# A change to a kernel

A Trainium2 kernel in raw Bass. Each change is traced through the code before it is run; then its result is given, and at the end why.

## The inputs

From the reference program:

~~~python
D_MODEL = 1024
BATCH = 1
SEQ = 256
DEPTH = 2
MLSTM_INNER = 2 * D_MODEL
MLSTM_HEADS = 4
MLSTM_HEAD_DIM = MLSTM_INNER // MLSTM_HEADS
MLSTM_CONV = 4
QKV_BLOCK = 4
MLSTM_CHUNK = 128
S5_GROUP = 16
S5_GROUPS = D_MODEL // S5_GROUP
S5_STATE = 64
S5_CHUNK = 128
DT_MIN = 0.001
DT_MAX = 0.1
D_FF = 2816
N_EXPERTS = 8
TOP_K = 2
N_EVEN = (DEPTH + 1) // 2
N_ODD = DEPTH // 2
DEEPNORM_ALPHA = (2 * DEPTH) ** 0.25
DEEPNORM_BETA = (8 * DEPTH) ** -0.25
LN_EPS = 1e-5
GRID_W = 64
CTX_LEN = 256
N_MIXERS = 3
EPS = 1e-6
ROPE_BASE = 10000.0
Q_BLOCK = 128
N_MOD = 6
MLA_HEADS = 8
MLA_NOPE = 128
MLA_ROPE = 64
MLA_V = 128
MLA_Q_RANK = 384
MLA_KV_RANK = 256
HG_HEADS = 8
HG_DK = D_MODEL // HG_HEADS
HG_DV = D_MODEL // HG_HEADS
HG_CHUNK = 64
DF_HEADS = 8
DF_DQK = D_MODEL // (2 * DF_HEADS)
DF_DV = 2 * DF_DQK
D_FF_2 = -(-(8 * D_MODEL) // (3 * 256)) * 256
N_MLA = (DEPTH + N_MIXERS - 1) // N_MIXERS
N_HG = (DEPTH + N_MIXERS - 2) // N_MIXERS
N_DF = DEPTH // N_MIXERS
def setup_inputs(seed=0):
    out = dict(first_inputs(seed))
    for name, value in second_inputs(seed + 1).items():
        if name != "x":
            out[name + "_2"] = value
    return out
def setup_inputs(seed=0):
    import zlib
    import numpy as np
    out = dict(_drawn_inputs(seed))
    spreads = {}
    factors = {'ada_b': 3.279,
     'ln_mix_g': 2.729,
     'ln_mix_b': 2.83,
     'ln_ffn_g': 2.924,
     'ln_ffn_b': 2.824,
     'mlstm_conv_b': 6.962,
     'mlstm_norm_w': 8.0,
     'mlstm_skip': 8.0,
     's5_lambda_re': 64.0,
     's5_lambda_im': 40.512,
     's5_b_re': 64.0,
     's5_b_im': 64.0,
     's5_c_re': 46.016,
     's5_c_im': 64.0,
     's5_log_dt': 55.424,
     's5_b_glu': 6.132,
     'norm1_w_2': 7.053,
     'norm2_w_2': 6.452,
     'mla_q_norm_w_2': 8.0,
     'mla_kv_norm_w_2': 8.0,
     'mla_qn_w_2': 8.0,
     'mla_qr_w_2': 8.0,
     'mla_kn_w_2': 8.0,
     'mla_kr_w_2': 8.0,
     'hg_o_norm_w_2': 27.082}
    for name, (base, spread) in spreads.items():
        noise = np.random.default_rng([zlib.crc32(name.encode()), seed]).standard_normal(out[name].shape)
        drawn = base * np.exp(spread * noise) if base else spread * noise
        out[name] = jnp.asarray(drawn.astype(out[name].dtype))
    for name, factor in factors.items():
        out[name] = (out[name] * factor).astype(out[name].dtype)
    return out
~~~

## The kernel

This version passes the check below. Parts that the changes do not touch are left out, as marked.

~~~python
from contextlib import ExitStack
import numpy as np
import concourse.bass as bass
from concourse import mybir
P = 128
F32 = mybir.dt.float32
ALU = mybir.AluOpType
ACT = mybir.ActivationFunctionType
AX = mybir.AxisListType
D = 1024
T = 256
DC = D // P
# ... lines 13 to 15 left out
DI = 2 * D
IC = DI // P
NH = 4
DH = DI // NH
HC = DH // P
# ... lines 21 to 34 left out
RING = 6
SLOT = 2048
NB = 4
BANK = 512
LEVELS = [64, 32, 16, 8, 4, 2, 1]
ADA_STAGES = {"a": (0, 6), "b": (6, 18), "c": (24, 24)}
def shape_constants():
    p = np.arange(P)
    parts = {}
    def put(name, a):
        full = np.zeros((P, a.shape[1]), np.float32)
        full[: a.shape[0]] = a
        parts[name] = full
    put("ident", np.eye(P))
    put("ones", np.ones((P, P)))
    put("block4", (p[:, None] // 4 == np.arange(32)[None]).astype(np.float32))
# ... lines 51 to 56 stand in the diff
    rows = T // 64
    row = np.repeat(np.arange(rows, dtype=np.float32), 64)
    col = np.tile(np.arange(64, dtype=np.float32), rows)
    inv = np.power(np.float32(10000.0), -np.arange(0, 32, 2, dtype=np.float32) / np.float32(32)).astype(np.float32)
    ar, ac = row[:, None] * inv, col[:, None] * inv
# ... lines 62 to 75 left out
    masks.append(np.eye(P, dtype=bool))
    put("levels", np.concatenate(masks, 1).astype(np.float32))
    put("earlier", (p[:, None] < p[None]).astype(np.float32))
    put("slots", np.tile(p[None], (P, 1)))
# ... lines 80 to 127 left out
ATTN_SEQ = attention_sequence()
TILES = [("ada_a", 12), ("m_in", 16), ("ada_b", 36), ("m_out", 8), ("ffn0", 3 * FSTEPS), ("ada_c", 48), ("glu", 8),
# ... lines 130 to 137 stand in the diff
        ("moe", 2 * FSTEPS * NE), ("ln3", 2), ("ctxT", 4), ("rms0", 1),
        ("mla_seq", len(MLA_SEQ)), ("rope", AH + 1), ("attn", len(ATTN_SEQ)), ("mla_o", 8), ("rms1", 1),
# ... lines 140 to 142 left out
def build_program(nc, w, const, out):
    _, cols = shape_constants()
    tile_of, job_of = reserve(TILES), reserve(JOBS)
    with ExitStack() as ctx:
        signals = {}
        def S(name):
            if name not in signals:
                signals[name] = ctx.enter_context(nc.semaphore(name))
            return signals[name]
        def sb(name, shape, scope=ctx):
            return scope.enter_context(nc.sbuf_tensor(name, shape, F32))
        loaded = [S(f"slot_loaded{i}") for i in range(RING)]
        tile_begun = S("tile_begun")
        bank_full = [S(f"bank_full{i}") for i in range(NB)]
        bank_out = [S(f"bank_out{i}") for i in range(NB)]
        psum = ctx.enter_context(nc.psum_tensor("psum", [P, 8, BANK], F32))
        ring = sb("ring", [P, RING, SLOT])
        cst = sb("cst", [P, const.shape[1] - 2 * P])
        prow = sb("prow", [P, 5, P])
        par = sb("par", [P, 5 * P])
        xT = sb("xT", [P, DC, T])
# ... lines 164 to 167 left out
        stat = sb("stat", [P, 2, T])
        zeros = sb("zeros", [P, P])
        router_w = sb("router_w", [P, DC, NE])
        one = sb("one", [P, 3])
        ln_eps, rms_eps = one[:, 1:2], one[:, 2:3]
        def c_(name):
            a, b = cols[name]
            return cst[:, a:b]
        ident, ones = c_("ident"), c_("ones")
# ... lines 177 to 180 left out
        def wait_tile(pe, t, it=None, per=0):
            pe.wait_ge(loaded[t % RING], val(16 * (t // RING + 1), it, 16 * (per // RING)))
        def wait_free(pe, j, it=None, per=0):
            if it is not None or j // NB > 0:
                pe.wait_ge(bank_out[j % NB], val(j // NB, it, per // NB))
        def wait_full(eng, j, it=None, per=0):
            eng.wait_ge(bank_full[j % NB], val(j // NB + 1, it, per // NB))
        def full(ins, j):
            ins.then_inc(bank_full[j % NB], 1)
        def out_of(ins, j):
            ins.then_inc(bank_out[j % NB], 1)
        def wait_out(eng, j, it=None, per=0):
            eng.wait_ge(bank_out[j % NB], val(j // NB + 1, it, per // NB))
        def bank(j):
            return psum[:, j % NB, :]
# ... lines 196 to 248 left out
        def col(name, k=0, n=1):
            a = prow_at[name] + k
            return par[:, a:a + n]
        act_in = sb("act_in", [P, DC, T])
        first = ctx.enter_context(ExitStack())
        xm = sb("xm", [P, IC, T + 4], first)
        zs = sb("zs", [P, IC, T], first)
        work = ExitStack()
        xc = sb("xc", [P, IC, T], work)
        qk = sb("qk", [P, IC, 2, T], work)
        vbuf = sb("vbuf", [P, 2, DI], work)
        bd = sb("bd", [P, 3, IC, P], work)
        qkv_small = sb("qkv_small", [P, 3, IC, 4], work)
        wgates = sb("wgates", [P, 3 * IC, 2 * NH], work)
# ... lines 263 to 270 stand in the diff
        nm = bd[:, 0].rearrange("p c o -> p (c o)").rearrange("p (h k t) -> p h k t", h=NH, k=2)
# ... lines 272 to 277 stand in the diff
        hid = zs[:, 0:4].rearrange("p (b a) t -> p b a t", a=2)
        sil = zs[:, 4:8].rearrange("p (b a) t -> p b a t", a=2)
# ... lines 280 to 379 left out
        def _(sp):
            def load(t, width, shape, src, it=None, per=0):
                if it is not None or t >= RING:
                    sp.wait_ge(tile_begun, val(t - RING + 2, it, per))
# ... lines 384 to 386 left out
                sp.dma_start(dst, src).then_inc(loaded[t % RING], 16)
            def load_cols(t, mat, n0, n, k0=0, kc=DC, it=None, per=0):
                src = mat[k0 * P:(k0 + kc) * P].rearrange("(c p) n -> p c n", p=P)[:, :, bass.ds(n0, n)]
                load(t, kc * n, [("p (c n) -> p c n", dict(c=kc))], src, it, per)
# ... lines 391 to 415 left out
            def stage_prep():
                sp.dma_start(cst[:], const[:, 0:cst.shape[1]]).then_inc(S("params_in"), 16)
# ... lines 418 to 421 left out
                for i, name in enumerate(("mlstm_wq", "mlstm_wk", "mlstm_wv")):
                    src = w[name][0].rearrange("(c n) i o -> (n i) c o", n=32)
                    sp.dma_start(qkv_small[:, i], src).then_inc(S("mlstm_small_in"), 16)
                sp.dma_start(wgates[:], w["mlstm_w_gates"][0].rearrange("(c p) g -> p c g", p=P)
                             ).then_inc(S("mlstm_small_in"), 16)
            def stage_ada0():
                ada(tile_of["ada_a"], w["ada_w"][0], 0, 12)
            def stage_mlstm():
                t0 = tile_of["m_in"]
                for j in range(16):
                    load_cols(t0 + j, w["mlstm_w_in"][0], 256 * j, 256)
                ada(tile_of["ada_b"], w["ada_w"][0], 12 * 256, 12)
# ... lines 434 to 440 stand in the diff
            def stage_s5():
                sp.dma_start(order_[:], const[:, cst.shape[1]:].rearrange("p (i s) -> p i s", i=2)
# ... lines 443 to 445 left out
                t0, glu = tile_of["glu"], w["s5_w_glu"][0]
# ... lines 447 to 478 left out
            def stage_ffn2():
                t0 = tile_of["ffn2"]
# ... lines 481 to 485 left out
                for i in range(12):
                    k0 = 4 * (i % 6)
# ... lines 488 to 518 left out
        def _(pe):
            def mm_pair(t, j, src, kc=DC, start=True, stop_=True, it=None, per_t=0, per_j=0, width=256):
# ... lines 521 to 523 left out
                for n in range(2):
                    for k in range(kc):
# ... lines 526 to 528 left out
                        if n == 0 and k == 0:
                            last.then_inc(tile_begun, 1)
                full(last, j)
            def stats(j, src, n, width=T, rows=P):
                wait_free(pe, j)
                for k in range(n):
                    last = pe.matmul(bank(j)[0:rows, 0:width], ones[0:rows, 0:rows], src(k), start=k == 0, stop=k == n - 1)
                full(last, j)
# ... lines 537 to 543 left out
            def ada_columns(stage, s, n):
                pe.wait_ge(S("mod_rows_out"), ADA_STAGES[stage][0] + s + 1)
# ... lines 546 to 551 left out
            def ada_step(stage, s, who, n):
# ... lines 553 to 562 left out
                for k in range(DC):
# ... lines 564 to 567 left out
                    if k in (0, DC - 1):
                        last.then_inc(tile_begun, 1)
# ... lines 570 to 576 left out
            def ffn(name, steps, ready):
                hid = ffn_bufs[name][0]
                t0, j0 = tile_of[name], job_of[name]
# ... lines 580 to 585 left out
                def down(t, i, it, last_step=False):
                    wait_tile(pe, t, it, 6)
                    wait_out(pe, j0 + 2 * i + 1, it, 4)
                    for n in range(DC):
                        for k in range(2):
                            last = pe.matmul(psum[:, NB + n // 2, (n % 2) * T:(n % 2 + 1) * T],
                                             ring[:, t % RING, k * D + n * P:k * D + (n + 1) * P],
                                             hid[:, i % 2, k], start=False, stop=last_step and k == 1,
                                             skip_group_check=True)
                            if n == 0 and k == 0:
                                last.then_inc(tile_begun, 1)
# ... lines 597 to 604 left out
            def stage_prep():
                pe.wait_ge(S("params_in"), 16 * (1 + len(prow_dmas)))
                for g in range(5):
                    turn(job_of["params"] + g, [prow[:, g, :]])
                pe.wait_ge(S("x_in"), 16)
                for g in range(4):
                    turn(job_of["xT"] + g, [xtok[:, a, (2 * g + d) * P:(2 * g + d + 1) * P]
                                            for d in range(2) for a in range(2)])
# ... lines 613 to 624 stand in the diff
                    wait_free(pe, j)
# ... lines 626 to 654 stand in the diff
                wait_free(pe, j)
                pe.wait_ge(S("gate_rows_ready"), 1)
                for a in range(2):
                    last = pe.matmul(bank(j)[:, a * NH:(a + 1) * NH], gate_rows[0:NH, 4, a * P:(a + 1) * P],
                                     ident[0:NH, 0:NH], start=True, stop=True)
                full(last, j)
                for h in range(NH):
                    j = job_of["m_rows"] + h
# ... lines 663 to 676 stand in the diff
                    for s in range(2):
                        for c in range(HC):
# ... lines 679 to 684 stand in the diff
                    wait_out(pe, job_of["m_v"] + 7)
                    for g in range(2):
                        wait_free(pe, j + 2 + g)
                        for e in range(2):
                            for s in range(2):
                                at = h * DH + (2 * g + e) * P
# ... lines 691 to 718 stand in the diff
                layer_norm(1)
            def stage_s5():
# ... lines 721 to 757 left out
            def stage_moe():
# ... lines 759 to 766 left out
                for g in range(4):
                    a, c0 = g // 2, 4 * (g % 2)
# ... lines 769 to 803 left out
                def experts(gathered):
                    t0, j0 = tile_of["moe"], job_of["moe"]
# ... lines 806 to 813 left out
                    def gate_or_up(t, j, u, it):
                        wait_tile(pe, t, it, per_t)
                        wait_free(pe, j, it, per_j)
                        for n in range(2):
                            for k in range(DC):
# ... lines 819 to 823 left out
                                if n == 0 and k == 0:
                                    last.then_inc(tile_begun, 1)
                        full(last, j)
                    def down(t, u, it):
# ... lines 828 to 830 left out
                        for k in range(2):
                            if gathered:
                                for n in range(2):
# ... lines 834 to 837 left out
                                    if n == 0 and k == 0:
                                        last.then_inc(tile_begun, 1)
                            else:
                                for n in range(DC):
# ... lines 842 to 844 left out
                                    if n == 0 and k == 0:
                                        last.then_inc(tile_begun, 1)
# ... lines 847 to 970 left out
            def stage_ffn2():
                rms2(1, [lambda k: rms_sq2[:, k, 0:T], lambda k: rms_sq2[:, k, T:T2]])
                pe.wait_ge(S("a2_ready"), 2)
                t0, j0 = tile_of["ffn2"], job_of["ffn2"]
# ... lines 975 to 988 left out
                for i in range(12):
                    t, k0 = t0 + 22 + i, 4 * (i % 6)
# ... lines 991 to 1004 left out
            def stage_hg():
# ... lines 1006 to 1014 left out
                for i in range(8):
# ... lines 1016 to 1019 left out
                    for a in range(2):
                        tok = (2 * (i % 2) + a) * P
                        for k in range(DC):
                            last = pe.matmul(bank(j)[:, a * T:(a + 1) * T], a2[:, k, tok:tok + P],
                                             ring[:, t % RING, k * 256:(k + 1) * 256], start=k == 0, stop=k == DC - 1)
                            if i % 2 == 0 and a == 0 and k == 0:
                                last.then_inc(tile_begun, 1)
# ... lines 1027 to 1050 left out
                for h in range(AH):
                    for d in range(2):
                        last = pe.matmul(o_at(h), state[:, d, h, T:T + P], ework[:, d, h], start=False, stop=False,
                                         skip_group_check=True)
# ... lines 1055 to 1115 left out
        def _(act):
            def root(j, dst, src, n, eps):
                wait_full(act, j)
                out_of(act.activation(dst, src, ACT.Sqrt, bias=eps[0:dst.shape[0]], scale=1.0 / n), j)
            def layer_norm(i):
                wait_out(act, job_of[f"ln{i}"])
                act.activation(sqr[:], res[:], ACT.Square).then_inc(S("ln_sq_ready"), 1)
                j = job_of[f"ln{i}"] + 1
                root(j, stat[:, 0], bank(j)[:, 0:T], D, ln_eps)
            def mod_rows_out(stage, s):
                act.wait_ge(tile_begun, tile_of[f"ada_{stage}"] + 2 * s + 2)
                act.activation(mod_rows, psum[:, 6, :], ACT.Copy).then_inc(S("mod_rows_out"), 1)
# ... lines 1128 to 1140 left out
            def stage_prep():
                wait_out(act, job_of["params"] + 4)
# ... lines 1143 to 1148 left out
            def stage_mlstm():
# ... lines 1150 to 1157 left out
                for c in range(IC):
                    act.wait_ge(S("conv_sum_ready"), c + 1)
                    act.activation(xc[:, c], xc[:, c], ACT.Silu, bias=col("mlstm_conv_b", c)).then_inc(S("conv_ready"), 1)
                    if c >= 2:
                        j = job_of["m_qk"] + c - 2
                        wait_full(act, j)
                        out_of(act.activation(qk[:, c - 2], bank(j).rearrange("p (a t) -> p a t", a=2), ACT.Copy), j)
                    if c % 2 and c >= 3:
                        mod_rows_out("b", c // 2 - 1)
                for c in range(IC - 2, IC):
                    j = job_of["m_qk"] + c
# ... lines 1169 to 1183 stand in the diff
                act.activation(gate_rows[0:NH, 6], gate_rows[0:NH, 6], ACT.Exp, scale=-1.0).then_inc(S("gate_rows_ready"), 1)
                for h in range(NH):
# ... lines 1186 to 1200 stand in the diff
                act.wait_ge(S("theta_ready"), 1)
                act.activation(sv[:, 3], sv[:, 3], ACT.Exp)
# ... lines 1203 to 1221 left out
            def stage_s5():
# ... lines 1223 to 1227 left out
                for i in range(4):
# ... lines 1229 to 1232 left out
                    for n in range(2):
                        last = act.activation(sil[:, i % 2, n], bank(j)[:, n * T:(n + 1) * T], ACT.Sigmoid,
                                              bias=col("s5_b_glu", DC + 2 * i + n))
                    out_of(last, j)
                layer_norm(2)
            def stage_moe():
# ... lines 1239 to 1254 left out
                def experts(gathered):
                    n_cols = SLOTS if gathered else T
                    def outputs(e, it):
                        act.wait_ge(S("hidden_free"), val(2 + FSTEPS * (e + 1), it, PAIR_STEPS))
                        act.activation(ye[:, 0:BANK], psum[:, NB, :], ACT.Copy)
                        act.activation(ye[:, BANK:D], psum[:, NB + 1, :], ACT.Copy).then_inc(S("ye_ready"), 1)
# ... lines 1261 to 1407 left out
        def _(dve):
# ... lines 1409 to 1413 left out
            def ada(count, l, c0, c1, at, n):
                dve.wait_ge(S("mods_full"), count)
                bias = col(f"ada_b{l}", c0, c1 - c0)[:, :, None].broadcast_to([P, c1 - c0, n])
# ... lines 1417 to 1453 left out
            def ffn_residual(m):
# ... lines 1455 to 1458 left out
                dve.scalar_tensor_tensor(res[:], xT[:], ALPHA, res[:], ALU.mult, ALU.add).then_inc(S("ln_sum_ready"), 1)
            def stage_prep():
# ... lines 1461 to 1466 left out
                for g in range(5):
                    j = job_of["params"] + g
                    wait_full(dve, j)
                    out_of(dve.tensor_copy(par[:, g * P:(g + 1) * P], bank(j)[:, 0:P]), j)
                for g in range(4):
# ... lines 1472 to 1477 stand in the diff
                    for c in range(IC):
# ... lines 1479 to 1484 stand in the diff
                modulate(0, 0, "mlstm_in_ready")
                for c in range(IC):
                    wait_out(dve, job_of["m_in"] + c // 2)
                    dve.tensor_scalar(xc[:, c], xm[:, c, 1:1 + T], col("conv_w", c), None, ALU.mult)
                    for k in range(1, CONV):
                        dve.drain()
# ... lines 1491 to 1507 stand in the diff
                dve.tensor_tensor_scan(g[0:NH, 3], g[0:NH, 7], g[0:NH, 1], 0.0, ALU.mult, ALU.add)
                dve.drain()
                dve.tensor_tensor(g[0:NH, 4], g[0:NH, 0], g[0:NH, 3], ALU.subtract)
                dve.drain()
                dve.tensor_tensor_scan(g[0:NH, 5], g[0:NH, 4], g[0:NH, 4], 0.0, ALU.max, ALU.max)
                dve.drain()
                dve.tensor_tensor(g[0:NH, 6], g[0:NH, 3], g[0:NH, 5], ALU.add)
                dve.tensor_scalar(g[0:NH, 5], g[0:NH, 5], -1.0, None, ALU.mult).then_inc(S("m_sum_ready"), 1)
                j = job_of["m_cT"]
                wait_full(dve, j)
                out_of(dve.tensor_copy(cT, bank(j)[:, 0:2 * NH].rearrange("p (s h) -> p s h", s=2)), j)
                wait_out(dve, job_of["m_qk"] + IC - 1)
                for h in range(NH):
# ... lines 1521 to 1540 stand in the diff
                    out_of(dve.scalar_tensor_tensor(recip_[:, 0], bank(j + 1)[:, 0:T], -1.0, recip_[:, 0],
                                                    ALU.mult, ALU.max), j + 1)
                    dve.drain()
                    dve.reciprocal(recip_[:, 1], recip_[:, 0])
                    dve.drain()
                    for g in range(2):
                        wait_full(dve, j + 2 + g)
# ... lines 1548 to 1574 stand in the diff
                    for n in range(2):
                        last = dve.tensor_scalar(res[:, 2 * g + n], bank(j)[:, n * T:(n + 1) * T],
                                                 mod1[:, 0, 16 + 2 * g + n, 0:1], None, ALU.mult)
                    out_of(last, j)
                dve.drain()
                dve.scalar_tensor_tensor(res[:], xT[:], ALPHA, res[:], ALU.mult, ALU.add).then_inc(S("ln_sum_ready"), 1)
# ... lines 1581 to 1629 left out
            def stage_s5():
# ... lines 1631 to 1643 left out
                def pair(c, i):
# ... lines 1645 to 1647 left out
                    dve.wait_ge(bank_full[j % NB], c + (j // NB + 1))
# ... lines 1649 to 1711 left out
                dve.scalar_tensor_tensor(res[:], xT[:], ALPHA, res[:], ALU.mult, ALU.add).then_inc(S("ln_sum_ready"), 1)
# ... lines 1713 to 1887 left out
            def stage_ffn2():
# ... lines 1889 to 1899 left out
                for half in range(2):
                    dve.wait_ge(S("ffn2_sum"), half + 1)
# ... lines 1902 to 1908 left out
            def stage_hg():
# ... lines 1910 to 1956 left out
                def att_out(n):
# ... lines 1958 to 1964 left out
                    else:
                        mask = c_("levels")[:, (lev - 1) * P:lev * P]
                        ins = dve.tensor_tensor(atts[n % 4], src, mask[:, None, :].broadcast_to([P, 4, P]), ALU.mult)
# ... lines 1968 to 2029 left out
        def _(pool):
            def bc(v, n):
                return v[:, :, None].broadcast_to([P, v.shape[1], n])
# ... lines 2033 to 2038 stand in the diff
            for i in range(2):
                step(bbar[:, i], bmat[:, i], bc(kr, SH), ALU.mult)
                step(btmp, bmat[:, 1 - i], bc(ki, SH), ALU.mult)
# ... lines 2042 to 2111 left out
def kernel(**inputs):
# ... lines 2113 to 2124 left out
    const = nc.dram_tensor("shape_constants", table.shape, F32, kind="ExternalInput").ap()
# ... lines 2126 to 2129 left out
~~~

## The check

Each version is built for the chip and then run in the instruction-level simulator with its race detector on. The run must end, and the outputs must be finite and agree with the reference within bounds. A version can fail by a data race, a semaphore race, a deadlock, NaN or inf, wrong values, a read of memory that it has not written, or a refusal by the build. The simulator fills memory that was never written with NaN and refuses most reads of bytes that still belong to an earlier tile.

## Change 1, to the kernel above

~~~diff
--- before.py
+++ after.py
@@ -51,6 +51,7 @@
     s = p[:, None, None] + P * np.arange(2)[None, :, None]
     put("causal", np.where(s <= np.arange(T)[None, None], 0.0, -1e30).reshape(P, 2 * T))
     put("partial", (p[:, None] % 32 == np.arange(2)[None]).astype(np.float32))
+    put("pick", (p[:, None] % 32 == np.arange(2 * NH)[None]).astype(np.float32))
     put("half", (p[:, None] // 64 == np.arange(2)[None]).astype(np.float32))
     put("parity", ((p[None] // SH) % 2 == p[:, None] // 64).astype(np.float32))
     put("before", np.tile((np.arange(NE)[None] < np.arange(NE)[:, None]).reshape(1, -1), (P, 1)))
@@ -130,8 +131,8 @@
          ("moe", 3 * FSTEPS * NE), ("mla_in", 3), ("mla_uq", 3), ("mla_ukv", 2), ("mla_o", 4),
          ("ffn2", 34), ("hg_z", 8), ("hg_q", 4), ("hg_i", 4), ("hg_g", 4), ("hg_o", 4),
          ("ffn3", 3 * FSTEPS)]
-JOBS = [("params", 5), ("xT", 4), ("m_in", 16), ("m_qk", 16), ("m_vT", 8), ("m_gates", 1),
-        ("m_fsel", 1), ("m_cT", 1), ("m_rows", NH), ("m_v", 8), ("m_head", 4 * NH), ("m_norm", 2 * NH),
+JOBS = [("params", 5), ("xT", 4), ("m_fold", 4), ("m_in", 16), ("m_qk", 16), ("m_fsel", 1),
+        ("m_v", 8), ("m_cT", 1), ("m_rows", NH), ("m_head", 4 * NH),
         ("m_out", 4), ("ln0", 2), ("ffn0", 2 * FSTEPS), ("ln1", 2), ("s_bT", 4), ("s_cT", 4),
         ("s_pair", NPAIR), ("glu", 8), ("ln2", 2), ("router", 1), ("u_tok", 4), ("gateT", 1),
         ("places", 1), ("gates", 4), ("scatterT", 4), ("gather", 16),
@@ -263,8 +264,10 @@
         work.close()
         order_ = sb("order", [P, 2, P], first)
         earlier, slots = order_[:, 0], order_[:, 1]
+        gate_w = wgates[:, 0:2 * IC].rearrange("p (k c) g -> p k c g", k=2)
+        gate_fold = act_in.rearrange("p c t -> p (c t)")[:, 0:12 * IC * NH].rearrange("p (k c g) -> p k c g", k=2, g=2 * NH)
+        lanes = act_in.rearrange("p c t -> p (c t)")[:, 4 * BANK - 4 * P:4 * BANK].rearrange("p (o m) -> p o m", o=4)
         mod_rows = stat.rearrange("p a t -> p (a t)")
-        vT = vbuf.rearrange("p a b -> p (a b)").rearrange("p (c t) -> p c t", t=T)
         xtok = zs.rearrange("p c t -> p (c t)")[:, 0:2 * D].rearrange("p (a d) -> p a d", a=2)
         hT = qk[:, :, 0, :]
         gate_rows = act_in
@@ -272,6 +275,9 @@
         decay = bd[:, 1, 0:4].rearrange("p c o -> p (c o)").rearrange("p (s t) -> p s t", s=2)
         scor = bd[:, 1, 4:12].rearrange("p c o -> p (c o)").rearrange("p (k s t) -> p k s t", k=2, s=2)
         recip_ = bd[:, 1, 12:16].rearrange("p c o -> p (c o)").rearrange("p (k t) -> p k t", k=2)
+        hsq = bd[:, 2, 0:8].rearrange("p c o -> p (c o)").rearrange("p (c t) -> p c t", t=T)
+        h_rstd = bd[:, 2, 8:12].rearrange("p c o -> p (c o)").rearrange("p (k t) -> p k t", k=2)
+        GATES, MEAN, VAR = NB, NB, NB + 1
         cT = small[:, 0:8].rearrange("p (s h) -> p s h", s=2)
         res = xm.rearrange("p c t -> p (c t)")[:, 0:DC * T].rearrange("p (c t) -> p c t", t=T)
         sqr = xm.rearrange("p c t -> p (c t)")[:, DC * T:2 * DC * T].rearrange("p (c t) -> p c t", t=T)
@@ -434,7 +440,7 @@
                 ada(tile_of["ada_b"] + 12, w["ada_w"][1], 0, 24)
                 t0 = tile_of["m_out"]
                 for j in range(8):
-                    load_cols(t0 + j, w["mlstm_w_out"][0], 256 * (j // 2), 256, k0=8 * (j % 2))
+                    load_cols(t0 + j, w["mlstm_w_out"][0], 256 * (j % 4), 256, k0=8 * (j // 4))
             def stage_ffn0():
                 w13 = w["ffn_w13"][0]
                 ffn(tile_of["ffn0"], w13[:, 0:FF], w13[:, FF:2 * FF], w["ffn_w2"][0])
@@ -613,12 +619,24 @@
             def stage_ada0():
                 for i in range(6):
                     ada_step("a", i, 0, 1)
+                    if i == 1:
+                        gate_weights()
                 ada_end("a", 1)
+            def gate_weights():
+                pe.wait_ge(S("lanes_ready"), 1)
+                pe.wait_ge(S("mlstm_small_in"), 64)
+                for o in range(4):
+                    j = job_of["m_fold"] + o
+                    wait_free(pe, j)
+                    full(pe.matmul(bank(j)[:, 0:6 * IC * NH], lanes[:, o], wgates.rearrange("p c g -> p (c g)"),
+                                   start=True, stop=True), j)
             def stage_mlstm():
                 pe.wait_ge(S("mlstm_in_ready"), 1)
                 for j in range(16):
                     mm_pair(tile_of["m_in"] + j, job_of["m_in"] + j, lambda k: act_in[:, k])
                 pe.wait_ge(S("block_diag_ready"), 3)
+                pe.wait_ge(S("gate_fold_ready"), 1)
+                pe.matmul(psum[:, GATES, 0:T], zeros[:], cst[:, 0:T], start=True, stop=False, skip_group_check=True)
                 for c in range(IC):
                     j = job_of["m_qk"] + c
                     pe.wait_ge(S("conv_ready"), c + 1)
@@ -626,29 +644,32 @@
                     for i in range(2):
                         last = pe.matmul(bank(j)[:, i * T:(i + 1) * T], bd[:, i, c], xc[:, c], start=True, stop=True)
                     full(last, j)
+                    if c % 4 == 3:
+                        for src, i in ((xc, 0), (xm, 2)):
+                            for k in range(c - 3, c + 1):
+                                g = 32 * (k % 4)
+                                last = pe.matmul(psum[g:g + 2 * NH, GATES, 0:T], gate_w[:, i // 2, k],
+                                                 src[:, k, 4 * (i // 2):4 * (i // 2) + T],
+                                                 start=False, stop=c == IC - 1 and i == 2, skip_group_check=True)
+                        if c == IC - 1:
+                            last.then_inc(S("gates_full"), 1)
                     if c % 2:
                         ada_step("b", c // 2, 0, 1)
-                for g in range(8):
-                    j = job_of["m_vT"] + g
-                    wait_free(pe, j)
-                    for i in range(2):
-                        last = pe.matmul(bank(j)[:, i * T:(i + 1) * T], bd[:, 2, 2 * g + i], xm[:, 2 * g + i, 4:4 + T],
-                                         start=True, stop=True)
-                    full(last, j)
-                j = job_of["m_gates"]
-                wait_free(pe, j)
-                wait_out(pe, job_of["m_qk"] + IC - 1)
-                wait_out(pe, job_of["m_vT"] + 7)
-                for i in range(3):
-                    for c in range(IC):
-                        src = vT[:, c] if i == 2 else qk[:, c, i]
-                        last = pe.matmul(bank(j)[0:8, 0:T], wgates[:, i * IC + c], src,
-                                         start=i == 0 and c == 0, stop=i == 2 and c == IC - 1)
-                full(last, j)
                 j = job_of["m_fsel"]
                 wait_free(pe, j)
-                wait_out(pe, job_of["m_gates"])
-                full(pe.matmul(bank(j)[0:NH, 0:T], ident[0:8, NH:2 * NH], gate_rows[0:8, 0], start=True, stop=True), j)
+                pe.wait_ge(S("gate_sums_ready"), 1)
+                for i in range(2):
+                    last = pe.matmul(bank(j)[0:NH, i * T:(i + 1) * T], c_("pick")[:, i * NH:(i + 1) * NH], gate_rows[:, 0],
+                                     start=True, stop=True)
+                full(last, j)
+                for g in range(8):
+                    a, c0 = g // 4, 4 * (g % 4)
+                    j = job_of["m_v"] + g
+                    wait_free(pe, j)
+                    for c in range(4):
+                        last = pe.matmul(bank(j)[:, c * P:(c + 1) * P], xm[:, c0 + c, 4 + a * P:4 + (a + 1) * P],
+                                         bd[:, 2, c0 + c], start=True, stop=True)
+                    full(last, j)
                 for i in range(2):
                     ada_step("b", 8 + i, 0, 1)
                 j = job_of["m_cT"]
@@ -663,14 +684,17 @@
                     wait_free(pe, j)
                     full(pe.matmul(bank(j), ident[0:NH, h:h + 1].broadcast_to([NH, P]),
                                    gate_rows[0:NH, 5:7].rearrange("p a t -> p (a t)"), start=True, stop=True), j)
-                for g in range(8):
-                    a, c0 = g // 4, 4 * (g % 4)
-                    j = job_of["m_v"] + g
-                    wait_free(pe, j)
-                    for c in range(4):
-                        last = pe.matmul(bank(j)[:, c * P:(c + 1) * P], xm[:, c0 + c, 4 + a * P:4 + (a + 1) * P],
-                                         bd[:, 2, c0 + c], start=True, stop=True)
-                    full(last, j)
+                def head_mean(h):
+                    wait_out(pe, job_of["m_head"] + 4 * h + 3)
+                    for k in range(HC):
+                        last = pe.matmul(psum[:, MEAN, 0:T], ones, hT[:, h * HC + k], start=k == 0, stop=k == HC - 1)
+                    last.then_inc(S("h_mean_full"), 1)
+                def head_var(h):
+                    pe.wait_ge(S("h_sq_ready"), h + 1)
+                    for k in range(HC):
+                        last = pe.matmul(psum[:, VAR, 0:T], ones, hsq[:, k], start=k == 0, stop=k == HC - 1)
+                    last.then_inc(S("h_var_full"), 1)
+                wait_out(pe, job_of["m_qk"] + IC - 1)
                 for h in range(NH):
                     j = job_of["m_head"] + 4 * h
                     wait_free(pe, j)
@@ -679,6 +703,8 @@
                             last = pe.matmul(bank(j)[:, s * T:(s + 1) * T], qk[:, h * HC + c, 1, s * P:(s + 1) * P],
                                              qk[:, h * HC + c, 0], start=c == 0, stop=c == HC - 1)
                     full(last, j)
+                    if h:
+                        head_mean(h - 1)
                     ada_step("b", 10 + 2 * h, 0, 1)
                     wait_out(pe, j)
                     stats(j + 1, lambda s: scor[:, h % 2, s], 2)
@@ -691,28 +717,30 @@
                                 last = pe.matmul(bank(j + 2 + g)[:, e * T:(e + 1) * T], vbuf[:, s, at:at + P],
                                                  scor[:, h % 2, s], start=s == 0, stop=s == 1)
                         full(last, j + 2 + g)
+                    if h:
+                        head_var(h - 1)
                     ada_step("b", 11 + 2 * h, 0, 1)
                 ada_end("b", 1)
-                for h in range(NH):
-                    j = job_of["m_norm"] + 2 * h
-                    wait_out(pe, job_of["m_head"] + 4 * h + 3)
-                    stats(j, lambda k: hT[:, h * HC + k], HC)
-                    pe.wait_ge(S("h_sq_ready"), h + 1)
-                    stats(j + 1, lambda k: vT[:, (h % 2) * HC + k], HC)
-                pe.wait_ge(S("h_out_ready"), 1)
-                for g in range(4):
-                    t, j = tile_of["m_out"] + 2 * g, job_of["m_out"] + g
-                    wait_tile(pe, t)
-                    wait_tile(pe, t + 1)
-                    wait_free(pe, j)
-                    for n in range(2):
-                        for k in range(IC):
-                            last = pe.matmul(bank(j)[:, n * T:(n + 1) * T],
-                                             ring[:, (t + k // 8) % RING, (k % 8) * 256 + n * P:(k % 8) * 256 + (n + 1) * P],
-                                             hT[:, k], start=k == 0, stop=k == IC - 1)
-                            if (n, k) in ((0, 0), (1, 8)):
-                                last.then_inc(tile_begun, 1)
-                    full(last, j)
+                head_mean(NH - 1)
+                for half in range(2):
+                    pe.wait_ge(S("h_out_ready"), 2 * half + 2)
+                    for g in range(4):
+                        t, j = tile_of["m_out"] + 4 * half + g, job_of["m_out"] + g
+                        wait_tile(pe, t)
+                        if half == 0:
+                            wait_free(pe, j)
+                        for n in range(2):
+                            for k in range(8):
+                                last = pe.matmul(bank(j)[:, n * T:(n + 1) * T],
+                                                 ring[:, t % RING, k * 256 + n * P:k * 256 + (n + 1) * P],
+                                                 hT[:, 8 * half + k], start=half == 0 and n == 0 and k == 0,
+                                                 stop=half == 1 and k == 7, skip_group_check=True)
+                                if n == 0 and k == 0:
+                                    last.then_inc(tile_begun, 1)
+                        if half == 1:
+                            full(last, j)
+                        elif g == 1:
+                            head_var(NH - 1)
                 layer_norm(0)
             def stage_ffn0():
                 ffn("ffn0", FSTEPS, lambda: pe.wait_ge(S("ffn0_in_ready"), 1))
@@ -1169,15 +1197,15 @@
                     wait_full(act, j)
                     out_of(act.activation(qk[:, c], bank(j).rearrange("p (a t) -> p a t", a=2), ACT.Copy), j)
                 mod_rows_out("b", 7)
-                for g in range(8):
-                    j = job_of["m_vT"] + g
-                    wait_full(act, j)
-                    out_of(act.activation(vT[:, 2 * g:2 * g + 2], bank(j).rearrange("p (a t) -> p a t", a=2), ACT.Copy), j)
                 wait_out(act, job_of["m_fsel"])
                 act.activation(gate_rows[0:NH, 2], gate_rows[0:NH, 2], ACT.Exp)
                 act.drain()
                 act.wait_ge(S("eps_ready"), 1)
                 act.activation(gate_rows[0:NH, 2], gate_rows[0:NH, 2], ACT.Ln, bias=one[0:NH, 0:1]).then_inc(S("ln_f_ready"), 1)
+                for g in range(4, 8):
+                    j = job_of["m_v"] + g
+                    wait_full(act, j)
+                    out_of(act.activation(vbuf[:, 1, (g - 4) * BANK:(g - 3) * BANK], bank(j), ACT.Copy), j)
                 for i in range(2):
                     mod_rows_out("b", 8 + i)
                 act.wait_ge(S("m_sum_ready"), 1)
@@ -1186,15 +1214,22 @@
                     for s in range(2):
                         act.wait_ge(S("decay_sum_ready"), 2 * h + s + 1)
                         act.activation(decay[:, s], decay[:, s], ACT.Exp, bias=cT[:, s, h:h + 1]).then_inc(S("decay_ready"), 1)
-                    for i in range(2):
-                        mod_rows_out("b", 10 + 2 * h + i)
-                for h in range(NH):
-                    wait_out(act, job_of["m_norm"] + 2 * h)
-                    act.activation(vT[:, (h % 2) * HC:(h % 2 + 1) * HC], hT[:, h * HC:(h + 1) * HC], ACT.Square
-                                   ).then_inc(S("h_sq_ready"), 1)
-                    j = job_of["m_norm"] + 2 * h + 1
-                    root(j, stat[:, h % 2], bank(j)[:, 0:T], DH, ln_eps)
+                    if h:
+                        head_squares(h - 1)
+                    mod_rows_out("b", 10 + 2 * h)
+                    if h:
+                        head_root(h - 1)
+                    mod_rows_out("b", 11 + 2 * h)
+                head_squares(NH - 1)
+                head_root(NH - 1)
                 layer_norm(0)
+            def head_squares(h):
+                act.wait_ge(S("h_centered"), h + 1)
+                act.activation(hsq, hT[:, h * HC:(h + 1) * HC], ACT.Square).then_inc(S("h_sq_ready"), 1)
+            def head_root(h):
+                act.wait_ge(S("h_var_full"), h + 1)
+                act.activation(h_rstd[:, h % 2], psum[:, VAR, 0:T], ACT.Sqrt, bias=ln_eps, scale=1.0 / DH
+                               ).then_inc(S("h_root_ready"), 1)
             def s5_exponentials():
                 act.wait_ge(S("s5_in"), 9 * 16)
                 act.activation(sv[:, 0], sv[:, 0], ACT.Exp).then_inc(S("dt_ready"), 1)
@@ -1472,6 +1507,10 @@
                     j = job_of["xT"] + g
                     wait_full(dve, j)
                     out_of(dve.tensor_copy(xT[:, 2 * g:2 * g + 2], bank(j).rearrange("p (a t) -> p a t", a=2)), j)
+                for o in range(4):
+                    last = dve.tensor_copy(lanes[:, o].rearrange("p (n i) -> p n i", i=4),
+                                           ident.rearrange("p (n o) -> p n o", o=4)[:, :, o:o + 1].broadcast_to([P, 32, 4]))
+                last.then_inc(S("lanes_ready"), 1)
                 dve.wait_ge(S("mlstm_small_in"), 64)
                 mask = c_("block4")[:, :, None].broadcast_to([P, 32, 4])
                 for i in range(3):
@@ -1479,6 +1518,19 @@
                         last = dve.tensor_tensor(bd[:, i, c].rearrange("p (n o) -> p n o", o=4),
                                                  qkv_small[:, i, c:c + 1].broadcast_to([P, 32, 4]), mask, ALU.mult)
                     last.then_inc(S("block_diag_ready"), 1)
+                qkv = qkv_small.rearrange("p i c o -> p (i c) o")
+                for o in range(4):
+                    j = job_of["m_fold"] + o
+                    wait_full(dve, j)
+                    out_of(dve.tensor_tensor(gate_fold[:, min(o, 1)],
+                                             bank(j)[:, 0:6 * IC * NH].rearrange("p (c g) -> p c g", g=2 * NH),
+                                             qkv[:, :, o:o + 1].broadcast_to([P, 3 * IC, 2 * NH]), ALU.mult), j)
+                    dve.drain()
+                    if o:
+                        dve.tensor_tensor(gate_fold[:, 0], gate_fold[:, 0], gate_fold[:, 1], ALU.add)
+                        dve.drain()
+                dve.tensor_tensor(gate_w[:, 0], gate_fold[:, 0, 0:IC], gate_fold[:, 0, IC:2 * IC], ALU.add)
+                dve.tensor_copy(gate_w[:, 1], gate_fold[:, 0, 2 * IC:3 * IC]).then_inc(S("gate_fold_ready"), 1)
             def stage_ada0():
                 ada(1, 0, 0, 24, 0, 1)
             def stage_mlstm():
@@ -1491,17 +1543,22 @@
                         last = dve.scalar_tensor_tensor(xc[:, c], xm[:, c, 1 + k:1 + k + T], col("conv_w", k * IC + c),
                                                         xc[:, c], ALU.mult, ALU.add)
                     last.then_inc(S("conv_sum_ready"), 1)
-                j = job_of["m_gates"]
-                wait_full(dve, j)
+                dve.wait_ge(S("gates_full"), 1)
                 g = gate_rows
-                out_of(dve.tensor_scalar(g[0:8, 0], bank(j)[0:8, 0:T], col("b_gates")[0:8], None, ALU.add), j)
+                dve.tensor_scalar(g[:, 0], psum[:, GATES, 0:T], col("b_gates"), None, ALU.add
+                                  ).then_inc(S("gate_sums_ready"), 1)
                 j = job_of["m_fsel"]
                 wait_full(dve, j)
-                f = bank(j)[0:NH, 0:T]
+                f = bank(j)[0:NH, T:2 * T]
+                dve.tensor_copy(g[0:NH, 0], bank(j)[0:NH, 0:T])
                 dve.tensor_scalar(g[0:NH, 1], f, 0.0, None, ALU.min)
                 dve.drain()
                 out_of(dve.scalar_tensor_tensor(g[0:NH, 2], g[0:NH, 1], 2.0, f, ALU.mult, ALU.subtract), j)
                 dve.memset(g[0:NH, 7], 1.0)
+                for v in range(4):
+                    j = job_of["m_v"] + v
+                    wait_full(dve, j)
+                    out_of(dve.tensor_copy(vbuf[:, 0, v * BANK:(v + 1) * BANK], bank(j)), j)
                 dve.wait_ge(S("ln_f_ready"), 1)
                 dve.tensor_tensor(g[0:NH, 1], g[0:NH, 1], g[0:NH, 2], ALU.subtract)
                 dve.drain()
@@ -1521,20 +1578,33 @@
                     j = job_of["m_rows"] + h
                     wait_full(dve, j)
                     out_of(dve.tensor_copy(nm[:, h], bank(j).rearrange("p (k t) -> p k t", k=2)), j)
-                for g in range(8):
-                    a, c0 = g // 4, 4 * (g % 4)
-                    j = job_of["m_v"] + g
-                    wait_full(dve, j)
-                    out_of(dve.tensor_copy(vbuf[:, a, c0 * P:(c0 + 4) * P], bank(j)), j)
                 causal = c_("causal").rearrange("p (s t) -> p s t", s=2)
-                for h in range(NH):
+                def decays(h):
                     for s in range(2):
                         dve.tensor_tensor(decay[:, s], nm[:, h, 0], causal[:, s], ALU.add).then_inc(S("decay_sum_ready"), 1)
+                def head_centre(h):
+                    dve.wait_ge(S("h_mean_full"), h + 1)
+                    hh = hT[:, h * HC:(h + 1) * HC]
+                    dve.scalar_tensor_tensor(hh, psum[:, MEAN:MEAN + 1, 0:T].broadcast_to([P, HC, T]), -1.0 / DH, hh,
+                                             ALU.mult, ALU.add).then_inc(S("h_centered"), 1)
+                def head_scale(h):
+                    hh, rstd = hT[:, h * HC:(h + 1) * HC], h_rstd[:, h % 2:h % 2 + 1]
+                    dve.wait_ge(S("h_root_ready"), h + 1)
+                    dve.reciprocal(rstd, rstd)
+                    dve.drain()
+                    dve.tensor_tensor(hh, hh, rstd.broadcast_to([P, HC, T]), ALU.mult)
+                    dve.wait_ge(S("skip_ready"), h + 1)
+                    dve.drain()
+                    dve.tensor_tensor(hh, hh, zs[:, h * HC:(h + 1) * HC], ALU.mult).then_inc(S("h_scaled"), 1)
+                decays(0)
+                for h in range(NH):
                     j = job_of["m_head"] + 4 * h
                     dve.wait_ge(S("decay_ready"), 2 * h + 2)
                     wait_full(dve, j)
                     out_of(dve.scalar_tensor_tensor(scor[:, h % 2], bank(j).rearrange("p (s t) -> p s t", s=2), DH ** -0.5,
                                                   decay[:], ALU.mult, ALU.mult), j)
+                    if h:
+                        head_centre(h - 1)
                     wait_full(dve, j + 1)
                     dve.tensor_tensor(recip_[:, 0], bank(j + 1)[:, 0:T], nm[:, h, 1], ALU.max)
                     dve.drain()
@@ -1548,27 +1618,14 @@
                         out_of(dve.tensor_tensor(hT[:, h * HC + 2 * g:h * HC + 2 * g + 2],
                                                bank(j + 2 + g).rearrange("p (a t) -> p a t", a=2),
                                                recip_[:, 1:2].broadcast_to([P, 2, T]), ALU.mult), j + 2 + g)
+                    if h + 1 < NH:
+                        decays(h + 1)
+                    if h:
+                        head_scale(h - 1)
+                head_centre(NH - 1)
                 ada(2, 0, 24, 48, 24, 1)
                 ada(2, 1, 0, 48, 48, 1)
-                for h in range(NH):
-                    j = job_of["m_norm"] + 2 * h
-                    wait_full(dve, j)
-                    hh = hT[:, h * HC:(h + 1) * HC]
-                    out_of(dve.scalar_tensor_tensor(hh, bank(j)[:, None, 0:T].broadcast_to([P, HC, T]), -1.0 / DH, hh,
-                                                  ALU.mult, ALU.add), j)
-                    wait_out(dve, j + 1)
-                    dve.reciprocal(stat[:, h % 2], stat[:, h % 2])
-                    dve.drain()
-                    dve.tensor_tensor(hh, hh, stat[:, h % 2:h % 2 + 1].broadcast_to([P, HC, T]), ALU.mult)
-                    dve.drain()
-                    for c in range(h * HC, (h + 1) * HC):
-                        dve.tensor_scalar(xc[:, c], xc[:, c], col("mlstm_skip", c), None, ALU.mult)
-                    dve.drain()
-                    for c in range(h * HC, (h + 1) * HC):
-                        dve.scalar_tensor_tensor(hT[:, c], hT[:, c], col("mlstm_norm_w", c), xc[:, c], ALU.mult, ALU.add)
-                    dve.drain()
-                    last = dve.tensor_tensor(hh, hh, zs[:, h * HC:(h + 1) * HC], ALU.mult)
-                last.then_inc(S("h_out_ready"), 1)
+                head_scale(NH - 1)
                 for g in range(4):
                     j = job_of["m_out"] + g
                     wait_full(dve, j)
@@ -2033,6 +2090,21 @@
             def step(*a):
                 pool.tensor_tensor(*a)
                 pool.drain()
+            pool.wait_ge(S("gates_full"), 1)
+            for h in range(NH):
+                for c in range(h * HC, (h + 1) * HC):
+                    pool.tensor_scalar(xc[:, c], xc[:, c], col("mlstm_skip", c), None, ALU.mult)
+                pool.drain()
+                hc = slice(h * HC, (h + 1) * HC)
+                pool.tensor_tensor(xc[:, hc], xc[:, hc], zs[:, hc], ALU.mult)
+                pool.drain()
+                for c in range(h * HC, (h + 1) * HC):
+                    last = pool.tensor_scalar(zs[:, c], zs[:, c], col("mlstm_norm_w", c), None, ALU.mult)
+                last.then_inc(S("skip_ready"), 1)
+            for h in range(NH):
+                hc = slice(h * HC, (h + 1) * HC)
+                pool.wait_ge(S("h_scaled"), h + 1)
+                pool.tensor_tensor(hT[:, hc], hT[:, hc], xc[:, hc], ALU.add).then_inc(S("h_out_ready"), 1)
             sn, kr, ki, cs = (sv[:, i] for i in (5, 10, 11, 12))
             pool.wait_ge(S("s5_params_ready"), 1)
             pool.wait_ge(S("s5_in"), 9 * 16)
~~~

### Trace

1. Hunks in order.
 - `pick` adds 8 constant columns.
 - JOBS gains `m_fold` 4, loses `m_vT`, `m_gates`, `m_norm`, and moves `m_v`.
 - New views: `gate_w` (in wgates), `gate_fold` and `lanes` (act_in), `hsq` and `h_rstd` (bd[:,2]); GATES=MEAN=bank 4, VAR=bank 5.
 - SP: `m_out` tiles become half-major.
 - PE: `gate_weights`, gate sums in bank 4, `m_fsel` on `pick`, `m_v` earlier, `head_mean`/`head_var`, split `m_out`.
 - ACT: half of `m_v`, squares and roots inside the head loop.
 - DVE: lanes, fold, gate sums, centre/scale.
 - Pool: skip and norm products, final add.

2. Job numbers: params 0-4, xT 5-8, m_fold 9-12, m_in 13-28, m_qk 29-44, m_fsel 45, m_v 46-53, m_cT 54, m_rows 55-58, m_head 59-74, m_out 75-78, ln0 79. The total to m_out falls from 92 to 79, so bank alignment shifts. The helpers use `j % NB` and `j // NB` with added periods, so printed code tolerates the shift. `reserve` and some loop bodies are left out.

3. Fold sizes. `gate_fold` takes 12*16*4=768 floats, `lanes` takes 1536..2047 of 2048: disjoint. The matmul width is 6*16*4=384, within 512, equal to wgates' 48*8. Algebra: lanes[p,4n+i]=ident[p,4n+o], so bank row 4n+i holds W[4n+o]. Multiplying by `qkv[:, :, o:o+1]` and summing over o gives the weight for input i. q and k parts add because both read xc; v keeps xm.

4. Could the fold deadlock in prep? PE finishes ada steps 0 and 1, then waits `lanes_ready` and 64 on `mlstm_small_in`. Three qkv DMAs plus wgates make exactly 64, issued in SP's prep. DVE increments `lanes_ready` before its own waits on m_fold. Job 9 needs job 5 out, done by DVE's xT loop. DVE overwrites wgates only after `wait_full` of job 12, when all four reads are complete. Drains separate the dependent fold operations.

5. Gate accumulation. The zeros matmul has `start=True` on all 128 partitions of bank 4, clearing bits in four quadrants, then writing zeros. With c=3, k=0..3 writes partitions 0,32,64,96, eight rows each; the Trainium skill's TensorE page permits output starts at those four column tiles. The last trip c=15 uses k=12..15. xc chunk 15 is covered by `conv_ready` 16; xm chunks are covered through DVE's wait on m_in. The rows between groups are zero from the first matmul, not NaN. Who writes `zeros`, and what PE wait orders it, is left out.

6. Is the bias harmful on extra rows? `col("b_gates")` now spans 128 partitions and `pick` sums p%32. This needs zeros in rows 32-39 and so on. The prow fill is left out. However, prep already turns the entire `prow[:, g, :]` and copies all of it to par, so prow must be readable; its padding value cannot be settled further here.

7. m_fsel: two starts in one bank at disjoint columns; clearing bits does not erase the first result, and neither accumulates later. PE waits `gate_sums_ready`; DVE overwrites g[0:NH,0] only after `wait_full`, so PE's read is finished. Input gates come from columns 0:T, forget from T:2T.

8. Removed waits on qk and vT: the gate sums no longer read either. Scores do, and `wait_out(pe, job_of["m_qk"] + IC - 1)` stands before them. m_v jobs 46-49 leave by DVE and 50-53 by ACT; job 50 waits for 46, through 53 for 49, and m_cT/m_rows wait for 50-53. Thus increments of one bank semaphore stay ordered, and vbuf is complete at `wait_out(pe, job_of["m_v"] + 7)`.

9. bd reuse. hsq occupies 8*128=1024=4*256 floats and h_rstd 512. ACT writes them after `wait_full` on m_v 53, so PE has finished bd[:,2]. decay, scor, recip_ lie in bd[:,1].

10. Head loop, h=1. ACT: exp(1), squares(0), mod rows 12, root(0), mod rows 13. DVE: scor(1), centre(0), outputs, decays(2), scale(0). PE: scores(1), mean(0), ada 12, values, var(0), ada 13. mean(0) needs job 62 out, given in DVE's trip 0. centre(0) needs only that; squares(0) needs centre(0); var(0) needs squares(0); root(0) needs var(0), and ACT's earlier mod rows 12 needs ada 12, already issued. No cycle.
 h=3 is alike. Afterwards, mean(3) follows `ada_end`, whose rows 16 and 17 ACT copied before squares(3).

11. Bank reuse. mean(1) overwrites bank 4 only after job 66 leaves, later on DVE than centre(0). var(1) waits for squares(1), after root(0) on ACT. squares(1) follows `h_var_full` 1, so hsq is free. h_rstd alternates, and scale(0) precedes centre(1), hence root(2). The DVE read of GATES precedes mean(0) through `gate_sums_ready`. The ada rows use bank 6; its column bank is left out.

12. Pool. `gates_full` follows every PE read of xc. For zs, conv_ready follows ACT's m_in work. xc*=skip, drain, xc*=zs, drain, zs*=norm_w; each core touches its own partitions anyway. `skip_ready` h+1 guards DVE's zs read, `h_scaled` h+1 guards Pool's hT read. Result h*rstd*w*z + skip*xc*z equals the old product.
 Does the later S5 start stall anyone? Printed S5 work waits on Pool only later; the ACT lines around `theta_ready` are partly hidden.

13. m_out. Half 0 needs `h_out_ready` 2, heads 0-1, hT 0..7; half 1 needs 4. Pool increments in order. Tiles: SP loads column j%4, rows 8*(j//4); PE reads t0+4*half+g. One tile_begun per tile gives 8 in order. Ring reuse holds: tile t waits for the begin of t-5.
 Four banks 3,0,1,2 stay open at once, one group region each. `start` fires only at half 0, n=0, k=0; n=1 finds clear bits and overwrites, half 1 adds. var(3) after g=1 of half 0 writes bank 5, and scale(3) needs it before `h_out_ready` 4: it is issued before that wait, so no deadlock.

14. Later aliases: res and sqr over xm follow PE's last xm reads; order_ over xc is loaded after ffn0's tile waits, which follow m_out. stat now holds only mod rows until layer_norm.

15. No printed fault was found. The riskiest new access is the four-bank half-open m_out with head 3 still being normalised; `pe.wait_ge(S("h_out_ready"), 2 * half + 2)` and the placement of `head_var(NH - 1)` close it. Residual doubt lies in prow padding, the zeros fill and hidden alignment. The forecast is that it will pass.

Verdict before the run: it passes the check (chance of passing: 79 in 100).

### Result

The version failed with a data race.

~~~text
RaceCondition: Single-core race (core 0)
READ(bd) without proper synchronization with prior op WRITE(bd) which is DVE instruction #167, but this READ is only synchronized with DVE instructions through #166.
Prior Instruction I-9849 : DVE TensorCopy wait:S[bank_full3]>=14 out=[dt.float32@bd_set:[[6144, 128], [1, 512]]] in=[dt.float32@psum_set+1536:[[4096, 128], [1, 512]]]  update:S[bank_out3]++1
Current Instruction I-9856 : DVE TensorTensor out=[dt.float32@bd_set+2048:[[6144, 128], [1, 256]]] in=[dt.float32@bd_set:[[6144, 128], [1, 256]], dt.float32@cst_set+288:[[2604, 128], [1, 256]]] op=AluOpType.add  update:S[decay_sum_ready]++1
~~~

## Trying a fix

DVE's `TensorCopy` I-9849 waits for `bank_full3` 14, which is job 55, and writes `nm[:, 0]`. I-9856 is the first addition in `decays(0)`: it reads `nm[:, 0, 0]` and `causal` and writes `decay`. DVE #167 is the copy; the read is ordered only through #166. The copies of jobs 56 to 58 have waits, but PE started those jobs without waiting for job 55 to leave. Before the change, the `m_v` copies stood between: a later bank-3 job waited for job 55's copy through `wait_free`, so its `wait_full` also ordered that copy. Change 1 moved them ahead of `m_rows`. The repair must complete job 55's copy before the first decay read. One drain before `decays(0)` does so, and completes the copies for all four heads; the other new DVE reads of DVE results have a drain or a semaphore chain.

~~~diff
--- before.py
+++ after.py
@@ -1597,4 +1597,5 @@
                     dve.drain()
                     dve.tensor_tensor(hh, hh, zs[:, h * HC:(h + 1) * HC], ALU.mult).then_inc(S("h_scaled"), 1)
+                dve.drain()
                 decays(0)
                 for h in range(NH):
~~~

The drain completes I-9849 and the copies for heads 1 to 3 before any read of `nm`, so the reported pair is ordered. It changes no count or allocation and waits for no other engine, so it adds no cycle. The remaining risk is a second fault behind this one: the Pool products, the half-open `m_out` banks, the padded bias rows or a left-out alias. Their printed waits hold on recount, so passing is likely. Chance of passing: 85 in 100.

The patched version passed the check.

The run confirms that the drain closes the reported pair and that no second fault shows in the check; the patched version was not run on a chip. The patch cures the fault: it orders all four `nm` copies before the first read and takes back nothing of the change. The cause's "waited for job 55's copy" mixes layouts: before the change, head 0's copy was job 52 on bank 0, and 55 was head 3's.

## Why change 1 failed

The rule comes from the message: a same-engine read needs proof that the earlier write finished, and program order on DVE is not that proof for the checker. DVE's `wait_full` proves what PE had waited for when it ran that job: the job before it on the same bank and PE's earlier waits, with what the signalling engines had finished by then. Here the last such wait before `decays(0)` is for job 58, for which PE had waited for job 54 but not for job 55.

Before the change, `m_rows` was 52 to 55 and `m_v` 56 to 63. PE's `wait_free` for each `m_v` job and DVE's `wait_full` chained back to the row copies. An explicit drain supplies the same proof.

On a chip (not run), the Trainium skill's VectorE page measures the stale read between consecutive operations and says that one intervening DVE operation removes it. Three stand here, so likely only the checker objects.

The trace in hindsight. Step 8 went wrong by omission. It followed the moved `m_v` jobs for banks and `vbuf`, but listed only the removed waits on qk and vT. The deleted DVE loop, `for g in range(8):` with `wait_full(dve, j)` and a copy into `vbuf[:, a, c0 * P:(c0 + 4) * P]`, also stood between the `nm` copies and their first reader.

Step 10 began at h=1 and never traced `decays(0)`, which the change puts right behind the row copies. The numbers of step 2 were enough to see it: on bank 3, job 59 follows job 55, and DVE waits for job 59 only after `decays(0)`.

Step 15 therefore wrongly found no printed fault and placed the risk in `m_out`, the padding, the zeros fill and hidden alignment, though both instructions of the racing pair were printed. The patched version passed with all of those as they were.

Step 14 also claimed when `order_` is loaded; the printed lines do not show the stage order that it leans on. The arithmetic for jobs, bank sizes and `m_out` tiles recounts correctly.

To carry over. When a change moves or deletes a block with waits between a DVE write and a DVE read, recompute which earlier DVE instruction the remaining waits prove complete, starting with the first trip of the consumer. A wait for a full bank proves what PE had waited for up to that job, the previous job on the same bank included, with what lies before those signals. It does not prove work that none of those signals covers.
